# A change to a kernel

A Trainium2 kernel in Tile. Each change is traced through the code before it is run; then its result is given, and at the end why.

## The inputs

From the reference program:

~~~python
D_MODEL = 2048
BATCH = 1
SEQ = 256
DEPTH = 1
MEM_LEN = 256
ATT_HEADS = 8
HEAD_DIM = 128
ATT_WIDTH = ATT_HEADS * HEAD_DIM
IDX_HEADS = 16
IDX_DIM = 64
TOPK_MAX = 256
Q_BLOCK = 128
POOL_WINDOWS = (2, 4, 8, 16)
N_POOL = len(POOL_WINDOWS)
POOL_GROUP = 128
POOL_WIDTH = N_POOL * POOL_GROUP
MEM_HEADS = 4
MEM_WIDTH = MEM_HEADS * HEAD_DIM
N_BRANCH = 3
D_FF = 5632
ALPHA = (2 * DEPTH) ** 0.25
BETA = (8 * DEPTH) ** -0.25
LN_EPS = 1e-5
SPLIT_SIZES = (ATT_WIDTH, ATT_WIDTH, ATT_WIDTH, IDX_HEADS * IDX_DIM, IDX_DIM, IDX_HEADS, POOL_WIDTH, MEM_WIDTH, N_BRANCH * D_MODEL)
SPLIT_IDX = tuple(int(v) for v in np.cumsum(SPLIT_SIZES)[:-1])
D_IN = int(sum(SPLIT_SIZES))
kernel_name = "hybrid_dsa_pool_mem_macaron_deepnorm"
f32 = jnp.float32
_drawn_inputs = setup_inputs
def setup_inputs(seed: int = 0) -> dict:
    key = jax.random.key(seed)
    ks = jax.random.split(key, 21)
    L, D = DEPTH, D_MODEL
    def n(k, shape, scale):
        return jax.random.normal(k, shape, jnp.float32) * scale
    return {
        "x": n(ks[0], (BATCH, SEQ, D), 1.0),
        "mem": n(ks[1], (BATCH, MEM_LEN, D), 1.0),
        "w_ffn1_up": n(ks[2], (L, D, 2 * D_FF), D ** -0.5),
        "w_ffn1_down": n(ks[3], (L, D_FF, D), BETA * D_FF ** -0.5),
        "ln1_g": 1.0 + n(ks[4], (L, D), 0.02),
        "ln1_b": n(ks[5], (L, D), 0.02),
        "w_in": n(ks[6], (L, D, D_IN), D ** -0.5),
        "b_gate": n(ks[7], (L, N_BRANCH * D), 0.1),
        "w_mem_kv": n(ks[8], (L, D, 2 * MEM_WIDTH), D ** -0.5),
        "w_pool": n(ks[9], (L, N_POOL, POOL_GROUP, POOL_GROUP), POOL_GROUP ** -0.5),
        "pool_scale": 1.0 + n(ks[10], (L, POOL_WIDTH), 0.02),
        "w_br_att": n(ks[11], (L, ATT_WIDTH, D), ATT_WIDTH ** -0.5),
        "w_br_pool": n(ks[12], (L, POOL_WIDTH, D), POOL_WIDTH ** -0.5),
        "w_br_mem": n(ks[13], (L, MEM_WIDTH, D), MEM_WIDTH ** -0.5),
        "w_out": n(ks[14], (L, D, D), BETA * D ** -0.5),
        "ln2_g": 1.0 + n(ks[15], (L, D), 0.02),
        "ln2_b": n(ks[16], (L, D), 0.02),
        "w_ffn2_up": n(ks[17], (L, D, 2 * D_FF), D ** -0.5),
        "w_ffn2_down": n(ks[18], (L, D_FF, D), BETA * D_FF ** -0.5),
        "ln3_g": 1.0 + n(ks[19], (L, D), 0.02),
        "ln3_b": n(ks[20], (L, D), 0.02),
    }
def setup_inputs(seed=0):
    import zlib
    import numpy as np
    out = dict(_drawn_inputs(seed))
    spreads = {}
    factors = {'b_gate': 5.65,
     'pool_scale': 166.624,
     'ln2_g': 2.717,
     'ln2_b': 2.872,
     'ln3_g': 24.785,
     'ln3_b': 24.433,
     'mem': 4.005,
     'ln1_b': 3.775,
     'w_mem_kv': 3.942,
     'w_br_mem': 3.864,
     'w_br_att': 6.968}
    for name, (base, spread) in spreads.items():
        noise = np.random.default_rng([zlib.crc32(name.encode()), seed]).standard_normal(out[name].shape)
        drawn = base * np.exp(spread * noise) if base else spread * noise
        out[name] = __import__('jax').numpy.asarray(drawn.astype(out[name].dtype))
    for name, factor in factors.items():
        out[name] = (out[name] * factor).astype(out[name].dtype)
    return out
~~~

## The kernel

This version passes the check below. Parts that the changes do not touch are left out, as marked.

~~~python
from contextlib import ExitStack, nullcontext
import numpy as np
import concourse.bass as bass
import concourse.tile as tile
from concourse import mybir
from concourse._compat import with_exitstack
F32 = mybir.dt.float32
F32R = mybir.dt.float32r
AF = mybir.ActivationFunctionType
ALU = mybir.AluOpType
AX = mybir.AxisListType
PSUM = bass.MemoryType.PSUM
DRAM = bass.MemoryType.DRAM
P = 128
SEQ = 256
D_MODEL = 2048
D_FF = 5632
KD = D_MODEL // P
KF = D_FF // P
NFF = D_FF // 512
ND = D_MODEL // 512
ATT_HEADS = 8
IDX_HEADS = 16
MEM_HEADS = 4
TOPK = 64
WINDOWS = (2, 4, 8, 16)
ALPHA = 2.0 ** 0.25
EPS = 1e-5
SCALE = P ** -0.5
BIG = 1e38
TAKEN = -3e38
W_CHUNKS = dict(q=(0, 1), k=(2, 3), v=(4, 5), qi=(6, 7), u=(8,), qm=(9,))
GL0 = 10
PAGES = dict(pg=22, gt=6)
TMPS = 8
HIDDEN = ((0, 4), (4, 8), (8, NFF))
class Layer:
    def __init__(self, ctx, tc):
        self.tc, self.nc = tc, tc.nc
        pool = lambda name, **kw: ctx.enter_context(tc.tile_pool(name=name, bufs=1, **kw))
        self.sb = pool("sb")
        self.ps = pool("ps", space=PSUM)
        self.dram = pool("dram", space=DRAM)
        self.n = 0
        self.waiting = []
    def after_mark(self):
        return self.tc.issue_after(self.mark.ins)
    def later(self, stages):
        self.waiting.append(stages)
    def tick(self):
        while self.waiting:
            if next(self.waiting[0], self) is not self:
                return True
            self.waiting.pop(0)
        return False
    def drain(self):
        while self.tick():
            pass
    def tile(self, tag, shape, dt=F32, bufs=1):
        self.n += 1
        return self.sb.tile(shape, dt, name=f"{tag}_{self.n}", tag=tag, bufs=bufs)
    def page(self, dt=F32, tag="pg"):
        return self.tile(tag, [P, 1024], dt, PAGES[tag])
    def pages(self, n, dt=F32R, tags=()):
        return [self.page(dt, tags[i] if i < len(tags) else "pg") for i in range(n)]
    def tmp(self, shape=(P, 512), dt=F32):
        return self.tile("tmp", list(shape), dt, TMPS)
    def acc(self):
        self.n += 1
        return self.ps.tile([P, 512], F32, name=f"acc_{self.n}", tag="ps", bufs=8)
    def tr(self):
        self.n += 1
        return self.ps.tile([P, 512], F32, name=f"tr_{self.n}", tag="ps", bufs=8)
    def split(self, h, l, src):
        self.nc.scalar.copy(h, src)
        self.nc.vector.tensor_sub(l, src, h.bitcast(F32))
    def split_scaled(self, h, l, src, scale):
        self.nc.scalar.activation(h, src, AF.Copy, scale=scale)
        self.nc.vector.scalar_tensor_tensor(l, src, scale, h.bitcast(F32), op0=ALU.mult, op1=ALU.subtract)
    def raw(self, shape=(P, 2, 512)):
        return self.tile("raw", list(shape), F32, 9)
    def load_half(self, src, i):
        raw = self.raw()
        self.nc.sync.dma_start(raw, src[:, 2 * i:2 * i + 2, :])
        return raw
    def halves(self, raw, paged=False):
        if paged:
            h, l = (self.page(F32R).rearrange("p (k n) -> p k n", k=2) for _ in range(2))
        else:
            h = self.tile("wh", [P, 2, 512], F32R, 4)
            l = self.tile("wl", [P, 2, 512], F32R, 4)
        self.split(h, l, raw)
        return h, l
    def load_w(self, src, paged=False, cut=None):
        out = []
        for i in range(2):
            if cut is None:
                out.append(self.halves(self.load_half(src, i), paged))
                continue
            raw = self.raw()
            h = self.tile("wh", [P, 2, 512], F32R, 4)
            l = self.tile("wl", [P, 2, 512], F32R, 4)
            for k in range(2):
                cut(2 * i + k)
                self.nc.sync.dma_start(raw[:, k, :], src[:, 2 * i + k, :])
                self.split(h[:, k, :], l[:, k, :], raw[:, k, :])
            out.append((h, l))
        return out
    def behind(self, ins):
        return nullcontext() if ins is None else self.tc.issue_after(ins.ins)
    def gemm(self, act, w, groups, head=0, tail=0, before=None, cut=None):
        nc = self.nc
        accs = [self.acc(), self.acc()]
        kts = 4 * groups
        def step(tt, kt, wh, wl):
            ah, al = act(kt, tt)
            for i, (a, b) in enumerate(((ah, wh), (ah, wl), (al, wh))):
                self.product = nc.tensor.matmul(accs[tt], lhsT=a, rhs=b, start=kt == 0 and i == 0,
                                                stop=kt == kts - 1 and i == 2)
        held = []
        for g in range(groups):
            if before is not None:
                before(g)
            with self.behind(self.scaled if head and g >= head - 2 else None):
                ws = self.load_w(w[g], paged=g < head - 2 or groups - tail <= g < groups - 2,
                                 cut=cut if g == 0 else None)
            parts = [(4 * g + kk, ws[kk // 2][0][:, kk % 2, :], ws[kk // 2][1][:, kk % 2, :]) for kk in range(4)]
            held += parts
            if g < head - 1 or groups > g + 1 > groups - tail:
                continue
            if g == head - 1 or g >= groups - tail:
                order = [(tt, part) for tt in range(2) for part in held]
            else:
                order = [(tt, part) for part in held for tt in range(2)]
            for tt, part in order:
                step(tt, *part)
            held = []
            self.tick()
        return accs
    def forms(self, hp, lp):
        nc = self.nc
        a = self.page()
        nc.vector.tensor_add(a, hp.bitcast(F32), lp.bitcast(F32))
        q = a.rearrange("p (j k i t) -> p i j k t", j=2, k=2, i=2)
        f = self.page()
        fv = f.rearrange("p (f k t) -> p f k t", f=4, k=2)
        nc.vector.tensor_sub(fv[:, 0], q[:, 1, 0], q[:, 1, 1])
        nc.vector.tensor_sub(fv[:, 1], fv[:, 0], q[:, 0, 0])
        nc.vector.tensor_sub(fv[:, 2], q[:, 0, 0], q[:, 1, 0])
        nc.vector.tensor_add(fv[:, 3], q[:, 0, 1], fv[:, 1])
        h, l = self.page(F32R), self.page(F32R)
        self.split(h, l, f)
        return h, l
    def pair(self, act, forms, w0, w1, groups, take):
        nc = self.nc
        banks, left = {}, {}
        others = range(1, groups)
        def add(bank, lhs, w, close=None):
            fresh = bank not in banks
            if fresh:
                banks[bank] = self.acc()
                left[bank] = {"00": 1, "01": 1, "10": 4, "11": 1}[bank] + 2 * len(others)
            left[bank] -= 1
            for k in range(2):
                ah, al = lhs(k)
                for i, (a, b) in enumerate(((ah, w[0]), (ah, w[1]), (al, w[0]))):
                    nc.tensor.matmul(banks[bank], lhsT=a, rhs=b[:, k, :], start=fresh and k == 0 and i == 0,
                                     stop=(close is not None or left[bank] == 0) and k == 1 and i == 2,
                                     skip_group_check=bank in ("10", "11"))
            if close is not None:
                take(close, banks[bank])
            if left[bank] == 0:
                take(bank, banks[bank])
        def quarter(g, i, j):
            return lambda k: act(4 * g + 2 * j + k, i)
        def form(i):
            return lambda k: tuple(v[:, (2 * i + k) * P:(2 * i + k + 1) * P] for v in forms)
        def whole(g, col, j):
            w = self.halves(self.load_half((w0, w1)[col][g], j))
            for i in range(2):
                add(f"{i}{col}", quarter(g, i, j), w)
        fill = [(g, 1, j) for j in range(2) for g in others]
        def filler():
            if fill:
                whole(*fill.pop(0))
        b00 = self.load_half(w0[0], 0)
        b01 = self.load_half(w1[0], 0)
        s = self.halves(b00)
        nc.vector.tensor_add(b00, b00, b01)
        add("10", quarter(0, 0, 0), s, "1")
        b10 = self.load_half(w0[0], 1)
        s = self.halves(b10)
        add("00", quarter(0, 0, 1), s)
        self.tick()
        b11 = self.load_half(w1[0], 1)
        s = self.halves(b00)
        nc.vector.tensor_add(b00, b00, b11)
        add("11", form(0), s, "5")
        filler()
        self.tick()
        s = self.halves(b00)
        nc.vector.tensor_add(b00, b00, b10)
        add("10", form(1), s, "16")
        nc.vector.tensor_add(b01, b01, b11)
        filler()
        s = self.halves(b01)
        add("10", form(2), s, "167")
        filler()
        self.tick()
        s = self.halves(b11)
        add("01", form(3), s)
        filler()
        s = self.halves(b00)
        add("10", quarter(0, 1, 1), s)
        while fill:
            filler()
        self.tick()
        for g in others:
            for j in range(2):
                whole(g, 0, j)
    def act_pages(self, hp, lp):
        def act(kt, tt):
            s = slice((kt % 4) * 256 + tt * P, (kt % 4) * 256 + tt * P + P)
            return hp[kt // 4][:, s], lp[kt // 4][:, s]
        return act
    def transpose4(self, src):
        t = self.tr()
        for i in range(4):
            self.nc.tensor.transpose(t[:, i * P:(i + 1) * P], src[:, i * P:(i + 1) * P], self.ident)
        return t
    @staticmethod
    def part(page, tt):
        return page.rearrange("p (k t) -> p k t", k=4)[:, :, tt * P:(tt + 1) * P]
    def to_feature(self, src, hpage, lpage, tt, scale=None):
        t = self.transpose4(src).rearrange("p (k t) -> p k t", k=4)
        h, l = self.part(hpage, tt), self.part(lpage, tt)
        if scale is None:
            self.split(h, l, t)
        else:
            self.split_scaled(h, l, t, scale)
    def load_split_T(self, src, hp, lp, i, c=slice(0, 1024), paged=False, queue=None):
        raw = self.page() if paged else self.raw((P, 1024))
        (queue or self.nc.scalar).dma_start(raw[:, c], src[:, 4 * i:4 * i + 4, :].rearrange("p k t -> p (k t)")[:, c])
        self.split(hp[i][:, c], lp[i][:, c], raw[:, c])
    def ffn(self, xh, xl, w_up, w_down, resid, g, b, finish, before_last=None, before=None, cut=None,
            filler=None):
        nc = self.nc
        act = self.act_pages(xh, xl)
        norm = Norm(self, resid, g, b)
        forms = None
        def place(ts, ph, pl):
            for tt in range(2):
                self.to_feature(ts[tt], ph, pl, tt)
                yield
        def up(j):
            s = {}
            def take(name, bank):
                if name in ("1", "5", "16", "167"):
                    s[name] = self.tmp()
                    nc.scalar.copy(s[name], bank)
                if name == "16":
                    nc.vector.tensor_sub(s["16"], s["5"], s["16"])
                elif name == "01":
                    nc.vector.tensor_add(s["16"], bank, s["16"])
                elif name == "11":
                    nc.vector.tensor_sub(s["167"], bank, s["167"])
                elif name == "00":
                    nc.vector.tensor_add(s["1"], bank, s["1"])
                elif name == "10":
                    s["10"] = bank
            self.pair(act, forms, w_up[j], w_up[NFF + j], 4, take)
            return (s["1"], s["10"]), (s["16"], s["167"])
        for lo, hi in HIDDEN:
            hh, hl = [], []
            for j in range(lo, hi):
                if j == 0:
                    a = self.gemm(act, w_up[0], 4, head=4 if before is None else 0, before=before, cut=cut)
                    u = self.gemm(act, w_up[NFF], 4)
                    forms = self.forms(xh[0], xl[0])
                else:
                    a, u = up(j)
                ph, pl = self.page(F32R), self.page(F32R)
                ts = [self.tmp(), self.tmp()]
                for tt, t in enumerate(ts):
                    nc.scalar.activation(t, a[tt], AF.Tanh, scale=0.5)
                    nc.vector.scalar_tensor_tensor(t, t, 1.0, a[tt], op0=ALU.add, op1=ALU.mult)
                    nc.vector.scalar_tensor_tensor(t, t, 0.25, u[tt], op0=ALU.mult, op1=ALU.mult)
                self.later(place(ts, ph, pl))
                hh.append(ph)
                hl.append(pl)
            last = hi == NFF
            if lo == 0:
                norm.load()
            if last:
                norm.load_scales()
            w = [w_down[n][lo:hi] for n in range(ND)]
            norm.add(self.act_pages(hh, hl), w, hi - lo, lo == 0, last, before_last,
                     3 if before_last is None else 2, self.forms(hh[0], hl[0]))
        norm.finish(finish, filler)
    def project_norm(self, act, w, groups, resid, g, b, finish):
        norm = Norm(self, resid, g, b)
        norm.load()
        norm.load_scales()
        norm.add(act, w, groups, True, True, None, 4)
        norm.finish(finish)
    def norm_to_feature(self, dram):
        def finish():
            hp = self.pages(ND)
            lp = self.pages(ND)
            self.out_pages = (hp, lp)
            def sink(tt, n, zz):
                self.to_feature(zz, hp[n], lp[n], tt)
                self.nc.gpsimd.dma_start(dram[tt * P:(tt + 1) * P, 512 * n:512 * n + 512], zz)
            return sink
        return finish
    def softmax(self, s, src, m):
        nc = self.nc
        st = self.tile("sm", [P, 4], F32, 4)
        nc.vector.tensor_reduce(st[:, 0:1], src, axis=AX.X, op=ALU.max, negate=True)
        nc.scalar.activation(s, src, AF.Exp, bias=st[:, 0:1], accum_out=st[:, 1:2])
        nc.vector.reciprocal(st[:, 2:3], st[:, 1:2])
        nc.vector.tensor_scalar(s, s, st[:, 2:3], None, op0=ALU.mult)
    def mm3(self, out, ah, al, bh, bl, start=True, stop=True):
        for i, (a, b) in enumerate(((ah, bh), (ah, bl), (al, bh))):
            self.nc.tensor.matmul(out, lhsT=a, rhs=b, start=start and i == 0, stop=stop and i == 2)
    def attend_heads(self, heads, qh, ql, kh, kl, vh, vl, oh, ol, base, causal, bias=None):
        nc = self.nc
        o = [None]
        def probabilities(i):
            out = []
            for tt in range(2):
# ... lines 332 to 336 left out
                s = self.tile("s1", [P, 256], F32, 4)
# ... lines 338 to 347 left out
        def turn(probs):
# ... lines 349 to 353 left out
            ph = self.tile("pt", [P, 2, 256], F32R, 2)
            pl = self.tile("pt", [P, 2, 256], F32R, 2)
# ... lines 356 to 360 left out
            return ph, pl
        def weigh(i, ph, pl):
            if i % 2 == 0:
                o[0] = self.tr()
            oo = o[0][:, (i % 2) * 256:(i % 2) * 256 + 256]
            for st in range(2):
                t0 = P if causal and st else 0
                vs = slice(st * 512 + i * P, st * 512 + i * P + P)
                self.mm3(oo[:, t0:], vh[:, vs], vl[:, vs], ph[:, st, t0:], pl[:, st, t0:],
                         start=st == 0, stop=st == 1)
            if i % 2:
                c = slice((i - 1) * 256, (i + 1) * 256)
                self.split(oh[:, c], ol[:, c], o[0])
        probs, turned = {}, {}
        for i in range(heads + 2):
            if i >= 2:
                weigh(i - 2, *turned.pop(i - 2))
            if 1 <= i <= heads:
                turned[i - 1] = turn(probs.pop(i - 1))
            if i < heads:
                probs[i] = probabilities(i)
            yield
class Norm:
    def __init__(self, layer, resid, g, b):
        self.layer, self.nc = layer, layer.nc
        self.resid, self.g, self.b = resid, g, b
    def load(self):
        L = self.layer
        self.z = [L.page(tag="gt") for _ in range(ND)]
        for n in range(ND):
            for tt in range(2):
                L.mark = self.nc.gpsimd.dma_start(self.z[n][:, 512 * tt:512 * tt + 512],
                                                  self.resid[tt * P:(tt + 1) * P, 512 * n:512 * n + 512])
    def load_scales(self):
        L = self.layer
        self.gb = [L.page(tag="gt" if i < 2 else "pg") for i in range(ND)]
        with L.after_mark():
            for n in range(ND):
                for i, v in enumerate((self.g, self.b)):
                    L.mark = self.nc.gpsimd.dma_start(
                        self.gb[n][:, 512 * i:512 * i + 512],
                        bass.AP(tensor=v.tensor, offset=v.offset + 512 * n, ap=[[0, P], [1, 512]]))
    def add(self, act, w, groups, first, last, before_last, tail, forms=None):
        L, nc = self.layer, self.nc
        if last:
            self.stats = [L.tile("stats", [P, ND, 6], F32, 2) for _ in range(2)]
        fresh = first
        def z(n, tt):
            return self.z[n][:, 512 * tt:512 * tt + 512]
        def whole(n):
            end = last and n == ND - 1
            accs = L.gemm(act, w[n], groups, tail=tail if end else 0, before=before_last if end else None)
            for tt in range(2):
                if fresh:
                    nc.vector.scalar_tensor_tensor(z(n, tt), z(n, tt), ALPHA, accs[tt], op0=ALU.mult, op1=ALU.add)
                else:
                    nc.vector.tensor_add(z(n, tt), z(n, tt), accs[tt])
                if last:
                    nc.vector.bn_stats(self.stats[tt][:, n, :], z(n, tt))
        def take(n):
            begun = set() if fresh else {"00", "01", "10", "11"}
            def on(name, bank):
                to = {"1": "00", "5": "01", "16": "01", "167": "11"}.get(name, name)
                zz = z(n + int(to[1]), int(to[0]))
                if to not in begun:
                    nc.vector.scalar_tensor_tensor(zz, zz, ALPHA, bank, op0=ALU.mult,
                                                   op1=ALU.subtract if name == "167" else ALU.add)
                    begun.add(to)
                else:
                    (nc.vector.tensor_sub if name in ("16", "167") else nc.vector.tensor_add)(zz, zz, bank)
                if last and name == to:
                    nc.vector.bn_stats(self.stats[int(to[0])][:, n + int(to[1]), :], zz)
            return on
        for n in range(0, ND, 2):
            if forms is None or last and n == ND - 2:
                whole(n)
                whole(n + 1)
            else:
                L.pair(act, forms, w[n], w[n + 1], groups, take(n))
    def finish(self, finish, filler=None):
        L, nc = self.layer, self.nc
        last_product = L.product if filler is None else None
        if filler is not None:
            filler()
        sink = finish()
        for tt in range(2):
            with L.tc.high_priority() if filler is None else nullcontext():
                mv = L.tile("mv", [P, 8], F32, 2)
                nc.vector.bn_aggr(mv[:, 0:2], self.stats[tt])
                nc.vector.tensor_scalar(mv[:, 2:3], mv[:, 1:2], EPS, None, op0=ALU.add)
                nc.gpsimd.tensor_tensor(mv[:, 3:4], mv[:, 2:3], L.mhalf, op=ALU.pow)
                nc.vector.scalar_tensor_tensor(mv[:, 4:5], mv[:, 3:4], mv[:, 3:4], mv[:, 2:3],
                                               op0=ALU.mult, op1=ALU.mult)
                nc.vector.tensor_scalar(mv[:, 5:6], mv[:, 4:5], -0.5, 1.5, op0=ALU.mult, op1=ALU.add)
                L.scaled = nc.vector.tensor_mul(mv[:, 6:7], mv[:, 3:4], mv[:, 5:6])
                for n in range(ND):
                    zz = self.z[n][:, 512 * tt:512 * tt + 512]
                    nc.vector.scalar_tensor_tensor(zz, zz, mv[:, 0:1], self.gb[n][:, :512],
                                                   op0=ALU.subtract, op1=ALU.mult)
                    nc.vector.scalar_tensor_tensor(zz, zz, mv[:, 6:7], self.gb[n][:, 512:],
                                                   op0=ALU.mult, op1=ALU.add)
                    with L.behind(last_product if tt == 0 else None):
                        sink(tt, n, zz)
@with_exitstack
def layer_kernel(ctx: ExitStack, tc: tile.TileContext, x, xT, memT, up1, down1, w_in, w_kw, b_gate, w_kv, w_pool,
                 pool_scale, br_att, br_pool, br_mem, w_out, up2, down2, ln, consts, band_c, out):
    nc = tc.nc
    L = Layer(ctx, tc)
    L.ident = L.tile("ident", [P, P])
    nc.gpsimd.dma_start(L.ident, consts[:, 2048:2176])
    L.mhalf = L.tile("mhalf", [P, 1])
    nc.gpsimd.memset(L.mhalf, -0.5)
    pscale = L.tile("pscale", [P, 4])
    nc.gpsimd.dma_start(pscale, pool_scale)
    h1_d = L.dram.tile([SEQ, D_MODEL], F32, name="h1_d")
    h2_d = L.dram.tile([SEQ, D_MODEL], F32, name="h2_d")
    xh = L.pages(ND)
    xl = L.pages(ND)
    x0 = L.page()
    idle = L.tile("s1", [P, 512], mybir.dt.bfloat16, 4)
    nc.vector.memset(idle, 0.0)
    nothing = L.tr()
    for i in range(10):
        nc.tensor.matmul(nothing, lhsT=idle[:, :P], rhs=idle, start=i == 0, stop=i == 9)
    mem = ([], [])
    def load_mem(g):
        for _ in range(2 if g < 2 else 0):
            for p in mem:
                p.append(L.page(F32R))
            L.load_split_T(memT, *mem, len(mem[0]) - 1)
    def feature_chunk(accs, scale=None):
        ph, pl = L.page(F32R), L.page(F32R)
        ts = [L.tmp(), L.tmp()]
        for tt, t in enumerate(ts):
            if scale is None:
                nc.scalar.copy(t, accs[tt])
            else:
                nc.scalar.activation(t, accs[tt], AF.Copy, scale=scale)
        def place():
            for tt in range(2):
                L.to_feature(ts[tt], ph, pl, tt)
            yield
        L.later(place())
        return ph, pl
    def token_chunk(accs):
        ph, pl = L.page(F32R), L.page(F32R)
        for tt in range(2):
            c = slice(512 * tt, 512 * tt + 512)
            L.split(ph[:, c], pl[:, c], accs[tt])
        return ph, pl
    mem_kv = []
    def mem_gemm(i):
        return (feature_chunk, token_chunk)[i](L.gemm(L.act_pages(*mem), w_kv[i], 4))
    def load_x(g):
        if g:
            L.load_split_T(xT, xh, xl, g, paged=True, queue=nc.sync)
    def load_x0(k):
        c = slice(256 * k, 256 * k + 256)
        nc.sync.dma_start(x0[:, c], xT[:, k, :])
        L.split(xh[0][:, c], xl[0][:, c], x0[:, c])
    L.ffn(xh, xl, up1, down1, x, ln[0], ln[1], L.norm_to_feature(h1_d), load_mem, load_x, load_x0,
          lambda: mem_kv.append(mem_gemm(0)))
    hh, hl = L.out_pages
    act = L.act_pages(hh, hl)
    mem_kv.append(mem_gemm(1))
    km, vm = mem_kv
    def proj(name, i=0):
        return L.gemm(act, w_in[W_CHUNKS[name][i]], 4)
    dc = L.page()
    with L.after_mark():
        nc.gpsimd.dma_start(dc, consts[:, :1024])
    dist = dc[:, :512].rearrange("p (a s) -> p a s", a=2)
    cm = dc[:, 512:].rearrange("p (a s) -> p a s", a=2)
    kwh, kwl = L.pages(2), L.pages(2)
    for i in range(2):
        raw = L.raw((P, 1024))
        nc.sync.dma_start(raw, w_kw[:, i, :])
        L.split(kwh[i], kwl[i], raw)
    ki = L.page(F32R)
    nc.vector.memset(ki.bitcast(F32), 0.0)
    kw_ps = L.tr()
    for kt in range(KD):
        c = slice((kt % 8) * P, (kt % 8) * P + P)
        t = slice((kt % 4) * 256, (kt % 4) * 256 + 256)
        L.mm3(kw_ps[:, :256], kwh[kt // 8][:, c], kwl[kt // 8][:, c], hh[kt // 4][:, t], hl[kt // 4][:, t],
              start=kt == 0, stop=kt == KD - 1)
    kw = L.tile("s1", [P, 256], F32, 4)
    nc.scalar.copy(kw, kw_ps[:, :256])
    kwsh, kwsl = L.tile("s1", [P, 256], F32R, 4), L.tile("s1", [P, 256], F32R, 4)
    L.split(kwsh[:64, :], kwsl[:64, :], kw_ps[:64, :256])
    both = L.tile("both", [64, P], F32R)
    for i in range(2):
        nc.vector.tensor_copy(both[:, 64 * i:64 * i + 64], L.ident[:64, :64])
    kb_ps = L.tr()
    for i, v in enumerate((kwsh, kwsl)):
        nc.tensor.matmul(kb_ps[:, 256 * i:256 * i + 256], lhsT=both, rhs=v[:64, :], start=True, stop=True)
    for i in range(2):
        r, c = slice(64 * i, 64 * i + 64), slice(256 * i, 256 * i + 256)
        nc.scalar.copy(ki[r, c], kb_ps[r, :256])
        nc.vector.tensor_copy(ki[r, 512 + 256 * i:768 + 256 * i], kb_ps[r, 256:])
    kih, kil = (ki[:, 512 * i:512 * i + 512].rearrange("p (a s) -> p a s", a=2) for i in range(2))
    wts = L.tile("wts", [P, 2, IDX_HEADS])
    wt_ps = L.tr()
    for tt in range(2):
# ... lines 565 to 597 left out
        raw = L.raw((P, 1024))
# ... lines 599 to 601 left out
    raw = L.tmp()
# ... lines 603 to 606 left out
    ph, pl = L.page(F32R), L.page(F32R)
    def pooling():
        halves = {}
        for g in range(5):
# ... lines 611 to 615 left out
            if g < 4:
# ... lines 617 to 622 left out
                pooled = L.tile("s1", [P, 256], F32, 4)
                nc.vector.tensor_mul(pooled, ps[:, :256], rc[:, g * 256:g * 256 + 256])
                halves[g] = L.tile("s1", [P, 256], F32R, 4), L.tile("s1", [P, 256], F32R, 4)
# ... lines 626 to 632 left out
    def gate(c):
        for br in range(3):
            n = br * ND + c
            accs = L.gemm(act, w_in[GL0 + n], 4)
            bg = L.tmp()
            nc.gpsimd.dma_start(bg, bass.AP(tensor=b_gate.tensor, offset=b_gate.offset + 512 * n, ap=[[0, P], [1, 512]]))
            gt = gates[br, c] = L.page(tag="gt")
            for tt in range(2):
                s = gt[:, 512 * tt:512 * tt + 512]
                nc.vector.tensor_add(s, accs[tt], bg)
                nc.scalar.activation(s, s, AF.Tanh, scale=0.5)
    ah, al = L.pages(2), L.pages(2)
    def choose():
        for tt in range(2):
            m = P * (tt + 1)
            work = score[:, tt, :m]
            nc.vector.tensor_tensor(work, work, cm[:, tt, :m], op=ALU.min)
            for r in range(TOPK // 8):
                m8 = L.tile("m8", [P, 8], F32, 2)
                nc.vector.max(m8, work)
                nc.vector.match_replace(work, m8, work, TAKEN)
            nc.vector.tensor_scalar(work, work, -2e38, 2 * BIG, op0=ALU.is_le, op1=ALU.mult)
            nc.vector.scalar_tensor_tensor(msel[:, tt, :m], work, -BIG, cm[:, tt, :m], op0=ALU.add, op1=ALU.min)
    def attend(hf):
        q = feature_chunk(proj("q", hf), SCALE)
        k = feature_chunk(proj("k", hf))
        v = token_chunk(proj("v", hf))
        L.drain()
        if hf == 0:
            choose()
        L.later(L.attend_heads(4, *q, *k, *v, ah[hf], al[hf], 4 * hf, True, (dist, msel)))
# ... lines 664 to 668 left out
    yh, yl = [], []
    def branch(c):
        acts = ((L.act_pages(ah, al), br_att, 2), (L.act_pages([ph], [pl]), br_pool, 1),
                (L.act_pages([mh], [ml]), br_mem, 1))
        for br, (a, w, groups) in enumerate(acts):
            accs = L.gemm(a, w[c], groups)
            gt = gates[br, c]
            for tt in range(2):
                s = gt[:, 512 * tt:512 * tt + 512]
                nc.vector.scalar_tensor_tensor(s, s, 1.0, accs[tt], op0=ALU.add, op1=ALU.mult)
        yh.append(L.page(F32R))
        yl.append(L.page(F32R))
        for tt in range(2):
            g = [gates[br, c][:, 512 * tt:512 * tt + 512] for br in range(3)]
            nc.vector.tensor_add(g[0], g[0], g[1])
            nc.vector.tensor_add(g[0], g[0], g[2])
        def place():
            for tt in range(2):
                L.to_feature(gates[0, c][:, 512 * tt:512 * tt + 512], yh[c], yl[c], tt, 0.5)
            yield
        L.later(place())
    branch(0)
    gate(2)
    branch(1)
    gate(3)
    branch(2)
    branch(3)
    L.project_norm(L.act_pages(yh, yl), w_out, 4, h1_d, ln[2], ln[3], L.norm_to_feature(h2_d))
    def finish():
        def sink(tt, n, zz):
            nc.sync.dma_start(out[tt * P:(tt + 1) * P, 512 * n:512 * n + 512], zz)
        return sink
    L.ffn(*L.out_pages, up2, down2, h2_d, ln[4], ln[5], finish)
def _w(a):
    k, n = a.shape
    return np.ascontiguousarray(a.reshape(k // 512, 4, P, n // 512, 512).transpose(3, 0, 2, 1, 4))
def _t(a):
    return np.ascontiguousarray(a.T.reshape(-1, P, a.shape[0]).transpose(1, 0, 2))
def _constants():
    f = np.float32
    pos = np.arange(SEQ)
    dist = pos[None, :] - pos[:, None]
    tiles = lambda a: a.reshape(2, P, SEQ).transpose(1, 0, 2).reshape(P, 2 * SEQ)
    cnt = np.minimum(pos[None, :] + 1, np.array(WINDOWS)[:, None])
    rc = np.broadcast_to((f(1.0) / cnt.astype(f)).reshape(1, -1), (P, 4 * SEQ))
# ... lines 714 to 719 left out
def kernel(x, mem, w_ffn1_up, w_ffn1_down, ln1_g, ln1_b, w_in, b_gate, w_mem_kv, w_pool, pool_scale, w_br_att,
# ... lines 721 to 725 left out
    rows = lambda a: np.ascontiguousarray(a.reshape(KD, P, -1).transpose(1, 0, 2))
    arrays = dict(
        x=np.ascontiguousarray(np.asarray(x)[0]),
        xT=_t(np.asarray(x)[0]),
        memT=_t(np.asarray(mem)[0]),
# ... lines 731 to 741 left out
        w_out=_w(np.asarray(w_out)[0]),
        up2=_w(np.asarray(w_ffn2_up)[0]),
        down2=_w(np.asarray(w_ffn2_down)[0]),
# ... lines 745 to 749 left out
    aps = {n: nc.dram_tensor(f"in_{n}", a.shape, mybir.dt.from_np(a.dtype), kind="ExternalInput").ap()
           for n, a in arrays.items()}
    out = nc.dram_tensor("out_0", (SEQ, D_MODEL), F32, kind="ExternalOutput").ap()
# ... lines 753 to 759 left out
~~~

## The check

Each version is built for the chip and then run in the instruction-level simulator with its race detector on. The run must end, and the outputs must be finite and agree with the reference within bounds. A version can fail by a data race, a semaphore race, a deadlock, NaN or inf, wrong values, a read of memory that it has not written, or a refusal by the build. The simulator fills memory that was never written with NaN and refuses most reads of bytes that still belong to an earlier tile. Tile gives a tile its slot at its first write; tiles of one tag take their slots in the order in which the code first writes them, while other ready work may be reordered; a deadlock over slots is found when the kernel is built. The race detector takes semaphore waits and drains, with what follows from them, as order. Queue order serves between TensorE's matmuls and transposes, except in the row-tile case below; on another engine it does not order a compute instruction's write after an earlier compute instruction's read, whatever the distance. It also counts as data races, when nothing orders them, two engines on one PSUM bank and 32-partition quadrant, reads included; two matmuls from different row tiles of one tiling mode into one bank and quadrant; and two Pool instructions in which different Q7 cores both read or both write the same 16 partitions, the cores being counted from each operand's start partition. A wait on an engine's compute instruction covers its earlier compute instructions. Most reads of SBUF or PSUM bytes last written under another tensor's name are refused, padding included.

## Change 1, to the kernel above

~~~diff
--- before.py
+++ after.py
@@ -43,8 +43,14 @@
         self.dram = pool("dram", space=DRAM)
         self.n = 0
         self.waiting = []
+        self.back = []
+        self.mark = None
     def after_mark(self):
-        return self.tc.issue_after(self.mark.ins)
+        return self.behind(self.mark)
+    def behind(self, ins):
+        return nullcontext() if ins is None else self.tc.issue_after(ins.ins)
+    def hold(self, page):
+        self.mark = self.nc.gpsimd.tensor_copy(self.tile("held", [P, 1], F32, 2), page.bitcast(F32)[:, :1])
     def later(self, stages):
         self.waiting.append(stages)
     def tick(self):
@@ -106,24 +112,22 @@
                 self.split(h[:, k, :], l[:, k, :], raw[:, k, :])
             out.append((h, l))
         return out
-    def behind(self, ins):
-        return nullcontext() if ins is None else self.tc.issue_after(ins.ins)
-    def gemm(self, act, w, groups, head=0, tail=0, before=None, cut=None):
+    def gemm(self, act, w, groups, head=0, tail=0, before=None, cut=None, between=None):
         nc = self.nc
         accs = [self.acc(), self.acc()]
         kts = 4 * groups
+        self.products = []
         def step(tt, kt, wh, wl):
             ah, al = act(kt, tt)
             for i, (a, b) in enumerate(((ah, wh), (ah, wl), (al, wh))):
-                self.product = nc.tensor.matmul(accs[tt], lhsT=a, rhs=b, start=kt == 0 and i == 0,
-                                                stop=kt == kts - 1 and i == 2)
+                self.products.append(nc.tensor.matmul(accs[tt], lhsT=a, rhs=b, start=kt == 0 and i == 0,
+                                                      stop=kt == kts - 1 and i == 2))
         held = []
         for g in range(groups):
             if before is not None:
                 before(g)
-            with self.behind(self.scaled if head and g >= head - 2 else None):
-                ws = self.load_w(w[g], paged=g < head - 2 or groups - tail <= g < groups - 2,
-                                 cut=cut if g == 0 else None)
+            ws = self.load_w(w[g], paged=g < head - 2 or groups - tail <= g < groups - 2,
+                             cut=cut if g == 0 else None)
             parts = [(4 * g + kk, ws[kk // 2][0][:, kk % 2, :], ws[kk // 2][1][:, kk % 2, :]) for kk in range(4)]
             held += parts
             if g < head - 1 or groups > g + 1 > groups - tail:
@@ -132,7 +136,9 @@
                 order = [(tt, part) for tt in range(2) for part in held]
             else:
                 order = [(tt, part) for part in held for tt in range(2)]
-            for tt, part in order:
+            for i, (tt, part) in enumerate(order):
+                if between is not None and g == head - 1 and i == len(held):
+                    between()
                 step(tt, *part)
             held = []
             self.tick()
@@ -151,7 +157,7 @@
         h, l = self.page(F32R), self.page(F32R)
         self.split(h, l, f)
         return h, l
-    def pair(self, act, forms, w0, w1, groups, take):
+    def pair(self, act, forms, w0, w1, groups, take, done):
         nc = self.nc
         banks, left = {}, {}
         others = range(1, groups)
@@ -179,45 +185,54 @@
             w = self.halves(self.load_half((w0, w1)[col][g], j))
             for i in range(2):
                 add(f"{i}{col}", quarter(g, i, j), w)
-        fill = [(g, 1, j) for j in range(2) for g in others]
-        def filler():
-            if fill:
-                whole(*fill.pop(0))
-        b00 = self.load_half(w0[0], 0)
-        b01 = self.load_half(w1[0], 0)
-        s = self.halves(b00)
-        nc.vector.tensor_add(b00, b00, b01)
-        add("10", quarter(0, 0, 0), s, "1")
-        b10 = self.load_half(w0[0], 1)
-        s = self.halves(b10)
-        add("00", quarter(0, 0, 1), s)
-        self.tick()
-        b11 = self.load_half(w1[0], 1)
-        s = self.halves(b00)
-        nc.vector.tensor_add(b00, b00, b11)
-        add("11", form(0), s, "5")
-        filler()
-        self.tick()
-        s = self.halves(b00)
-        nc.vector.tensor_add(b00, b00, b10)
-        add("10", form(1), s, "16")
-        nc.vector.tensor_add(b01, b01, b11)
-        filler()
-        s = self.halves(b01)
-        add("10", form(2), s, "167")
-        filler()
-        self.tick()
-        s = self.halves(b11)
-        add("01", form(3), s)
-        filler()
-        s = self.halves(b00)
-        add("10", quarter(0, 1, 1), s)
-        while fill:
-            filler()
-        self.tick()
-        for g in others:
-            for j in range(2):
-                whole(g, 0, j)
+        raw = {}
+        def one():
+            raw["00"] = self.load_half(w0[0], 0)
+            raw["01"] = self.load_half(w1[0], 0)
+            s = self.halves(raw["00"])
+            nc.vector.tensor_add(raw["00"], raw["00"], raw["01"])
+            add("10", quarter(0, 0, 0), s, "1")
+        def two():
+            raw["10"] = self.load_half(w0[0], 1)
+            s = self.halves(raw["10"])
+            add("00", quarter(0, 0, 1), s)
+        def five():
+            raw["11"] = self.load_half(w1[0], 1)
+            s = self.halves(raw["00"])
+            nc.vector.tensor_add(raw["00"], raw["00"], raw["11"])
+            add("11", form(0), s, "5")
+        def six():
+            s = self.halves(raw["00"])
+            nc.vector.tensor_add(raw["00"], raw["00"], raw["10"])
+            nc.vector.tensor_add(raw["01"], raw["01"], raw["11"])
+            add("10", form(1), s, "16")
+        def seven():
+            s = self.halves(raw["01"])
+            add("10", form(2), s, "167")
+        def three():
+            s = self.halves(raw["11"])
+            add("01", form(3), s)
+        def four():
+            s = self.halves(raw["00"])
+            add("10", quarter(0, 1, 1), s)
+        units = [[lambda g=g, j=j, col=col: whole(g, col, j) for g in others for j in range(2)] for col in range(2)]
+        return ([one, two, five, six, seven], [units[1][0], three, units[1][1], four] + units[1][2:],
+                units[0] + [done])
+    def stream(self, parts):
+        front, middle, back = parts
+        behind = self.back
+        for i in range(max(len(front), len(behind))):
+            for step in behind[i:i + 1] + front[i:i + 1]:
+                step()
+        self.back = back
+        for i, step in enumerate(middle):
+            step()
+            if i > 1:
+                self.tick()
+    def flush(self):
+        for step in self.back:
+            step()
+        self.back = []
     def act_pages(self, hp, lp):
         def act(kt, tt):
             s = slice((kt % 4) * 256 + tt * P, (kt % 4) * 256 + tt * P + P)
@@ -238,12 +253,12 @@
             self.split(h, l, t)
         else:
             self.split_scaled(h, l, t, scale)
-    def load_split_T(self, src, hp, lp, i, c=slice(0, 1024), paged=False, queue=None):
-        raw = self.page() if paged else self.raw((P, 1024))
-        (queue or self.nc.scalar).dma_start(raw[:, c], src[:, 4 * i:4 * i + 4, :].rearrange("p k t -> p (k t)")[:, c])
-        self.split(hp[i][:, c], lp[i][:, c], raw[:, c])
+    def load_split_T(self, src, hp, lp, i, queue, page=None):
+        raw = self.raw((P, 1024)) if page is None else page
+        queue.dma_start(raw, src[:, 4 * i:4 * i + 4, :].rearrange("p k t -> p (k t)"))
+        self.split(hp[i], lp[i], raw)
     def ffn(self, xh, xl, w_up, w_down, resid, g, b, finish, before_last=None, before=None, cut=None,
-            filler=None):
+            filler=None, between=None):
         nc = self.nc
         act = self.act_pages(xh, xl)
         norm = Norm(self, resid, g, b)
@@ -252,7 +267,7 @@
             for tt in range(2):
                 self.to_feature(ts[tt], ph, pl, tt)
                 yield
-        def up(j):
+        def up(j, hh, hl):
             s = {}
             def take(name, bank):
                 if name in ("1", "5", "16", "167"):
@@ -268,30 +283,36 @@
                     nc.vector.tensor_add(s["1"], bank, s["1"])
                 elif name == "10":
                     s["10"] = bank
-            self.pair(act, forms, w_up[j], w_up[NFF + j], 4, take)
-            return (s["1"], s["10"]), (s["16"], s["167"])
+            def done():
+                gated((s["1"], s["10"]), (s["16"], s["167"]), hh, hl)
+            return self.pair(act, forms, w_up[j], w_up[NFF + j], 4, take, done)
+        def gated(a, u, hh, hl):
+            ph, pl = self.page(F32R), self.page(F32R)
+            ts = [self.tmp(), self.tmp()]
+            for tt, t in enumerate(ts):
+                nc.scalar.activation(t, a[tt], AF.Tanh, scale=0.5)
+                nc.vector.scalar_tensor_tensor(t, t, 1.0, a[tt], op0=ALU.add, op1=ALU.mult)
+                nc.vector.scalar_tensor_tensor(t, t, 0.25, u[tt], op0=ALU.mult, op1=ALU.mult)
+            self.later(place(ts, ph, pl))
+            hh.append(ph)
+            hl.append(pl)
         for lo, hi in HIDDEN:
             hh, hl = [], []
             for j in range(lo, hi):
                 if j == 0:
-                    a = self.gemm(act, w_up[0], 4, head=4 if before is None else 0, before=before, cut=cut)
+                    a = self.gemm(act, w_up[0], 4, head=4 if before is None else 0, before=before, cut=cut,
+                                  between=between)
                     u = self.gemm(act, w_up[NFF], 4)
                     forms = self.forms(xh[0], xl[0])
+                    gated(a, u, hh, hl)
                 else:
-                    a, u = up(j)
-                ph, pl = self.page(F32R), self.page(F32R)
-                ts = [self.tmp(), self.tmp()]
-                for tt, t in enumerate(ts):
-                    nc.scalar.activation(t, a[tt], AF.Tanh, scale=0.5)
-                    nc.vector.scalar_tensor_tensor(t, t, 1.0, a[tt], op0=ALU.add, op1=ALU.mult)
-                    nc.vector.scalar_tensor_tensor(t, t, 0.25, u[tt], op0=ALU.mult, op1=ALU.mult)
-                self.later(place(ts, ph, pl))
-                hh.append(ph)
-                hl.append(pl)
+                    self.stream(up(j, hh, hl))
             last = hi == NFF
             if lo == 0:
+                self.hold(hh[1])
                 norm.load()
             if last:
+                self.hold(hh[0])
                 norm.load_scales()
             w = [w_down[n][lo:hi] for n in range(ND)]
             norm.add(self.act_pages(hh, hl), w, hi - lo, lo == 0, last, before_last,
@@ -302,7 +323,7 @@
         norm.load()
         norm.load_scales()
         norm.add(act, w, groups, True, True, None, 4)
-        norm.finish(finish)
+        return norm.finish(finish, defer=True)
     def norm_to_feature(self, dram):
         def finish():
             hp = self.pages(ND)
@@ -387,10 +408,11 @@
     def load(self):
         L = self.layer
         self.z = [L.page(tag="gt") for _ in range(ND)]
-        for n in range(ND):
-            for tt in range(2):
-                L.mark = self.nc.gpsimd.dma_start(self.z[n][:, 512 * tt:512 * tt + 512],
-                                                  self.resid[tt * P:(tt + 1) * P, 512 * n:512 * n + 512])
+        with L.after_mark():
+            for n in range(ND):
+                for tt in range(2):
+                    L.mark = self.nc.gpsimd.dma_start(self.z[n][:, 512 * tt:512 * tt + 512],
+                                                      self.resid[tt * P:(tt + 1) * P, 512 * n:512 * n + 512])
     def load_scales(self):
         L = self.layer
         self.gb = [L.page(tag="gt" if i < 2 else "pg") for i in range(ND)]
@@ -433,16 +455,27 @@
             return on
         for n in range(0, ND, 2):
             if forms is None or last and n == ND - 2:
+                L.flush()
                 whole(n)
                 whole(n + 1)
             else:
-                L.pair(act, forms, w[n], w[n + 1], groups, take(n))
-    def finish(self, finish, filler=None):
+                L.stream(L.pair(act, forms, w[n], w[n + 1], groups, take(n), lambda: None))
+    def finish(self, finish, filler=None, defer=False):
         L, nc = self.layer, self.nc
-        last_product = L.product if filler is None else None
+        mark = L.products[-12] if defer else None
         if filler is not None:
             filler()
         sink = finish()
+        def rows(tt, mv, ins):
+            with L.tc.high_priority() if filler is None else nullcontext():
+                for n in range(ND):
+                    zz = self.z[n][:, 512 * tt:512 * tt + 512]
+                    nc.vector.scalar_tensor_tensor(zz, zz, mv[:, 0:1], self.gb[n][:, :512],
+                                                   op0=ALU.subtract, op1=ALU.mult)
+                    nc.vector.scalar_tensor_tensor(zz, zz, mv[:, 6:7], self.gb[n][:, 512:],
+                                                   op0=ALU.mult, op1=ALU.add)
+                    with L.behind(ins):
+                        sink(tt, n, zz)
         for tt in range(2):
             with L.tc.high_priority() if filler is None else nullcontext():
                 mv = L.tile("mv", [P, 8], F32, 2)
@@ -452,15 +485,10 @@
                 nc.vector.scalar_tensor_tensor(mv[:, 4:5], mv[:, 3:4], mv[:, 3:4], mv[:, 2:3],
                                                op0=ALU.mult, op1=ALU.mult)
                 nc.vector.tensor_scalar(mv[:, 5:6], mv[:, 4:5], -0.5, 1.5, op0=ALU.mult, op1=ALU.add)
-                L.scaled = nc.vector.tensor_mul(mv[:, 6:7], mv[:, 3:4], mv[:, 5:6])
-                for n in range(ND):
-                    zz = self.z[n][:, 512 * tt:512 * tt + 512]
-                    nc.vector.scalar_tensor_tensor(zz, zz, mv[:, 0:1], self.gb[n][:, :512],
-                                                   op0=ALU.subtract, op1=ALU.mult)
-                    nc.vector.scalar_tensor_tensor(zz, zz, mv[:, 6:7], self.gb[n][:, 512:],
-                                                   op0=ALU.mult, op1=ALU.add)
-                    with L.behind(last_product if tt == 0 else None):
-                        sink(tt, n, zz)
+                nc.vector.tensor_mul(mv[:, 6:7], mv[:, 3:4], mv[:, 5:6])
+            if tt and defer:
+                return lambda: rows(1, mv, L.products[-1])
+            rows(tt, mv, mark)
 @with_exitstack
 def layer_kernel(ctx: ExitStack, tc: tile.TileContext, x, xT, memT, up1, down1, w_in, w_kw, b_gate, w_kv, w_pool,
                  pool_scale, br_att, br_pool, br_mem, w_out, up2, down2, ln, consts, band_c, out):
@@ -476,7 +504,7 @@
     h2_d = L.dram.tile([SEQ, D_MODEL], F32, name="h2_d")
     xh = L.pages(ND)
     xl = L.pages(ND)
-    x0 = L.page()
+    x0 = L.page(tag="gt")
     idle = L.tile("s1", [P, 512], mybir.dt.bfloat16, 4)
     nc.vector.memset(idle, 0.0)
     nothing = L.tr()
@@ -487,7 +515,7 @@
         for _ in range(2 if g < 2 else 0):
             for p in mem:
                 p.append(L.page(F32R))
-            L.load_split_T(memT, *mem, len(mem[0]) - 1)
+            L.load_split_T(memT, *mem, len(mem[0]) - 1, nc.scalar)
     def feature_chunk(accs, scale=None):
         ph, pl = L.page(F32R), L.page(F32R)
         ts = [L.tmp(), L.tmp()]
@@ -513,7 +541,7 @@
         return (feature_chunk, token_chunk)[i](L.gemm(L.act_pages(*mem), w_kv[i], 4))
     def load_x(g):
         if g:
-            L.load_split_T(xT, xh, xl, g, paged=True, queue=nc.sync)
+            L.load_split_T(xT, xh, xl, g, nc.sync, L.page(tag="gt"))
     def load_x0(k):
         c = slice(256 * k, 256 * k + 256)
         nc.sync.dma_start(x0[:, c], xT[:, k, :])
@@ -537,7 +565,7 @@
         nc.sync.dma_start(raw, w_kw[:, i, :])
         L.split(kwh[i], kwl[i], raw)
     ki = L.page(F32R)
-    nc.vector.memset(ki.bitcast(F32), 0.0)
+    L.zeroed = nc.vector.memset(ki.bitcast(F32), 0.0)
     kw_ps = L.tr()
     for kt in range(KD):
         c = slice((kt % 8) * P, (kt % 8) * P + P)
@@ -550,7 +578,8 @@
     L.split(kwsh[:64, :], kwsl[:64, :], kw_ps[:64, :256])
     both = L.tile("both", [64, P], F32R)
     for i in range(2):
-        nc.vector.tensor_copy(both[:, 64 * i:64 * i + 64], L.ident[:64, :64])
+        with L.behind(L.zeroed):
+            nc.vector.tensor_copy(both[:, 64 * i:64 * i + 64], L.ident[:64, :64])
     kb_ps = L.tr()
     for i, v in enumerate((kwsh, kwsl)):
         nc.tensor.matmul(kb_ps[:, 256 * i:256 * i + 256], lhsT=both, rhs=v[:64, :], start=True, stop=True)
@@ -693,12 +722,12 @@
     gate(3)
     branch(2)
     branch(3)
-    L.project_norm(L.act_pages(yh, yl), w_out, 4, h1_d, ln[2], ln[3], L.norm_to_feature(h2_d))
+    rest = L.project_norm(L.act_pages(yh, yl), w_out, 4, h1_d, ln[2], ln[3], L.norm_to_feature(h2_d))
     def finish():
         def sink(tt, n, zz):
             nc.sync.dma_start(out[tt * P:(tt + 1) * P, 512 * n:512 * n + 512], zz)
         return sink
-    L.ffn(*L.out_pages, up2, down2, h2_d, ln[4], ln[5], finish)
+    L.ffn(*L.out_pages, up2, down2, h2_d, ln[4], ln[5], finish, between=rest)
 def _w(a):
     k, n = a.shape
     return np.ascontiguousarray(a.reshape(k // 512, 4, P, n // 512, 512).transpose(3, 0, 2, 1, 4))
~~~

### Trace

1. The hunks, in order.
 - `Layer`: new `back`, `mark`, `hold` (a Pool copy into new tag "held", [P,1] F32, bufs 2). `behind` moves up.
 - `gemm`: `products` list, a `between` hook at `i == len(held)`. The edge behind `self.scaled` is gone.
 - `pair`: now returns three lists of steps. `stream` and `flush` run them, with col-0 units deferred (tags raw, wh, wl, tmp, ps).
 - `load_split_T`: whole pages. x0 and load_x move from tag pg to gt.
 - `ffn`: `gated` runs inside `done`. `hold(hh[1])` and `hold(hh[0])` are added.
 - `Norm`: `load` runs behind the mark, `add` streams, `finish` can defer `rows(1)`.
 - Main: `L.zeroed` edge, and `between=rest` for the second ffn.

2. Are all hidden pages present and written when read? In 0..3, j=0 calls `gated` at once. j=1 leaves its back. The stream of j=2 runs it, so `done` appends hh[1], and j=3 appends hh[2]. After the loop hh has 3 entries, so `hold(hh[1])` indexes safely. Writing happens in `place`, two yields per chunk. `middle` has 8 steps for groups=4 and ticks at i=2..7, six ticks. hh[1]'s two stages therefore run in j=2's middle, before the hold in code. Column 0 lies in the tt=0 part, which is written.

3. hh[3] is appended during the first `norm.add` stream: behind has 7 steps (6 units, done), front has 5. `act_pages(hh, hl)` holds the list and indexes it lazily. Middle: i=0 g1j0, 1 three, 2 g1j1 with tick, 3 four with tick, 4 and 5 g2, 6 g3j0. Both stages of hh[3] have run by the end of i=3; the first read is at i=6. For 8..11 there are 3 groups: middle is g1j0, three, g1j1+tick, four+tick, g2j0, g2j1. hh[2] is first read at i=4, after two ticks. `hold(hh[0])` follows j=10, while j=8's page was placed in j=9's middle. Closed by the tick positions. `forms(hh[0], hl[0])` reads pages placed in the same way.

4. Does the arithmetic of `pair` keep its order? Bank "10" gets one, six, seven, four, then col-0 units: the same order as before, so snapshots "1", "16", "167" see only their products. Bank "11" gets five first, and col-1 units start only in the middle. The counts agree: "10" is 4+2·len(others); "00", "01" and "11" are 1+2·len(others). For raw: one splits 00, then 00+=01; five splits, then 00+=11; six splits, then 00+=10 and 01+=11; seven splits 01; three splits 11; four splits 00. The old sequence is the same; only the 01 addition comes before the form(1) products, which read s and not raw 01.

5. Do the tmp slots run out? At `done` of pair j-1 inside stream j: the old pair holds "1", "16", "167" (3). The new pair holds "1", "16", "167" (3), because "5" is freed by the `tensor_sub` in "16". `ts` needs 2. Total 8 = TMPS. At "167", before "5" is freed, 3+4=7. The previous `ts` was transposed in the earlier middle. Freeing "5" depends only on work earlier than `ts`, so no wait cycle arises.

6. PSUM banks: the old pair keeps "00" and "10", the new one opens "10", "00", "11", making 5. "01" opens after the old two are consumed, and `tr` tiles add one at a time. Eight slots suffice. Every bank is a separate tile, so the Trainium skill's rule that a first matmul clears bits of its whole bank and quadrants (PSUM) reaches no other open group. Group reads in the middle are the snapshots of "10" and "11", and each read precedes the next product by a tracked dependency on that tile.

7. Raw slots: four long raws plus transient ones, of 9. Each transient raw is freed by its split. wh/wl use 4 slots and are consumed in code order. Both close.

8. Pages: at `forms` in 0..4, x 8 + x forms 2 + hh 6 + four forms pages = 20; then a and f are freed and hh[3] adds 2, again 20. In the last range: 8+2+4+gb 2 = 16, +4 = 20, -2+2 = 20, limit 22. mem's 8 come after x is free, `flush` having run the last hidden unit long before. The tag gt holds x0 plus three load_x pages, 4 of 6, each freed by its splits before z.

9. The deferred row block. In `project_norm`, yh/yl 8, gb 2 and paged weights 8 give 18; four slots are free for hp[0], lp[0], hp[1], lp[1]. The rest need the paged weights, which hold parts 0..7. With tail 4 the last order is all tt=0 and then all tt=1. `products[-12]` is the first product of tt=1 part 12, after parts 0..7 were consumed. Statistics of tt=0 need only accs[0], finished by then. So transposes between the last products do not wait on those products.

10. `rest` runs in the second ffn at g=3, i=16, after all tt=0 products and before the first tt=1 product. `L.products[-1]` is evaluated at the call, so it is the last tt=0 product. The tt=1 columns of hp/lp are written there, before tt=1 reads them. Slots: out pages 8, paged weights 8, gb 2 = 18. wh/wl hold groups 2 and 3, exactly 4 each, and `rest` needs none. PSUM: accs[0], four transposes, then accs[1] first written, within 8. h2_d rows of tt=1 are stored before `norm.load` reads them in code, and Tile tracks that DRAM tile. mv has 2 slots, the next user being the last finish. z keeps its gt slots until `rest`; the next z is loaded later.

11. Other callers of `finish`: with `defer` false, `mark` is None, both `rows` calls run and nothing returns. `products` comes from `whole(3)` for the deferred one. `product` and `scaled` have no printed reader left.

12. Is `hold` legal? Pool reads and writes SBUF, both operands [P,1] from partition 0, F32 through the bitcast, so each core stays on its own partitions. The loads behind it depend on nothing later than hh. Since h2_d stores precede it in code, no cycle on the Pool queue. `L.mark` is always set by hold before its first use. `L.zeroed` precedes the `both` copies; ki's slot needs about 18 pages, so the edge cannot close a loop.

13. Space is near the limit: pg 90112, gt 24576, raw 36864, wh and wl 32768, tmp 16384, s1 4096, pt 4096, ident and both 1024: 209920. Small printed tags add under 1 KiB. The usable amount by the Trainium skill (SBUF) is about 208 KiB = 212992. "held" adds at most 64 B after padding. Left-out lines may hold other tags, but growth is 64 B.

14. Forecast: no fault was found. The riskiest new access is the late write of tt=1 columns by `rest`; `if between is not None and g == head - 1 and i == len(held)` closes it. Next comes the exact fill of 8 tmps, closed by the release of "5". What remains is exact slot pressure under reordering.

Verdict before the run: it passes the check (chance of passing: 83 in 100).

### Result

The version passed the check. It also gave the right result on a Trainium2 chip.

## Why change 1 passed

A near version read memory that it had not written, or went out of bounds:

~~~text
RuntimeError: Attempt to read data for sbuf tensor pg_1027_5178 (id: 948) accessed memory that's potentially conflicting with
  - pg_696_3517 (line 67, id: 643)
~~~

From that version to this one:

~~~diff
--- before.py
+++ after.py
@@ -228,5 +228,5 @@
         for i, step in enumerate(middle):
             step()
-            if i > 2:
+            if i > 1:
                 self.tick()
     def flush(self):
~~~

The place most easily broken is the last hidden chunk of `HIDDEN`'s range (8, NFF), with NFF = 11. Its `done` sits in `back`, so `gated` appends hh[2] only in the first half of the first `norm.add` stream. `place` then fills the page in two stages, token tile 0 and then 1, one per `self.tick()`.

With three groups, `middle` is g1j0, three, g1j1, four, g2j0, g2j1. `whole` for g2j0, at i=4, reads both token tiles of hh[2]. `if i > 1:` ticks after i=2 and i=3, so both stages are written first, with no tick to spare.

The near version had `if i > 2:`. Its ticks fell after i=3 and i=4, so g2j0 preceded the tile 1 stage in code. Tile orders what the code writes earlier; it cannot supply a later write. The columns still carried the slot's former tile, and the message refuses `pg_1027_5178` over `pg_696_3517`. The number after `pg_` is the tile counter `self.n`; counting tiles through the first `ffn` makes 1027 the first page of hh[2] in range (8, NFF), and 696 the first page of hh[3] in range (4, 8). Four-group ranges first read hh[3] at i=6 and hold under either threshold. The deciding rule, that most reads of bytes last written under another tensor's name are refused, comes from the check and the message; the counts come from the code.

The trace in hindsight. Step 3 decided it: it counts two ticks, after i=2 and i=3, before hh[2] is first read at i=4 in the three-group range. The near version's run confirms there is no tick to spare. One clause of step 8 is false: `flush` there runs only the back of the first down pair, while the last hidden chunk's deferred units, which read x, run in the first `norm.add` stream. Its conclusion that x is free before mem stands. Recounts agree: 7 deferred steps against 5 in `front`, 8 tmps, five banks, 20 pages, `products[-12]` as tt=1 part 12, and 209920 bytes for the listed tags. Step 14 ranked `rest` and the tmps as riskiest and left out the tick threshold, though step 3 had closed it. The pass settles the doubts over exact slot pressure and over the tight space total, where step 13 left room for tags in left-out lines.

To carry over. When a change defers a producer into the next unit's step list and fills its page by ticks, count the ticks before the first read in the shortest range, and require every stage of the page to come before it in code.
